# A change to a kernel

A Trainium2 kernel in raw Bass. Each change is traced through the code before it is run; then its result is given, and at the end why.

## The inputs

From the reference program:

~~~python
D_MODEL = 1024
BATCH = 1
SEQ = 256
DEPTH = 2
MEM_LEN = 256
CONV_DIM = 512
CONV_WIDTH = 3
MLA_HEADS = 8
QK_NOPE_DIM = 64
QK_ROPE_DIM = 32
V_HEAD_DIM = 64
Q_RANK = 384
KV_RANK = 256
ROPE_BASE = 10000.0
Q_BLOCK = 128
XATTN_HEADS = 4
XATTN_HEAD_DIM = D_MODEL // XATTN_HEADS
N_EXPERTS = 64
TOP_K = 8
N_GROUPS = 8
TOPK_GROUPS = 4
EXPERT_DIM = 256
SHARED_DIM = 256
ROUTE_SCALE = 2.5
LN_EPS = 1e-5
RMS_EPS = 1e-6
DEEPNORM_ALPHA = (2 * DEPTH) ** 0.25
DEEPNORM_BETA = (8 * DEPTH) ** -0.25
IN_SPLIT_SIZES = (CONV_DIM, CONV_DIM, CONV_DIM, Q_RANK, KV_RANK, QK_ROPE_DIM, D_MODEL, D_MODEL)
IN_DIM = 3 * CONV_DIM + Q_RANK + KV_RANK + QK_ROPE_DIM + 2 * D_MODEL
kernel_name = 'hybrid_conv_mla_memxattn_moe_deepnorm'
~~~

The reference program's inputs, by name, type and shape:

~~~text
x: float32 [1, 256, 1024]
mem: float32 [1, 256, 1024]
positions: int32 [1, 256]
w_in: float32 [2, 1024, 4256]
w_conv: float32 [2, 3, 1, 512]
w_conv_out: float32 [2, 512, 1024]
q_norm: float32 [2, 384]
w_uq: float32 [2, 384, 768]
kv_norm: float32 [2, 256]
w_uk: float32 [2, 256, 512]
w_uv: float32 [2, 256, 512]
w_attn_out: float32 [2, 512, 1024]
w_mix_out: float32 [2, 1024, 1024]
ln1_g: float32 [2, 1024]
ln1_b: float32 [2, 1024]
w_xq: float32 [2, 1024, 1024]
w_xk: float32 [2, 1024, 1024]
w_xv: float32 [2, 1024, 1024]
w_xo: float32 [2, 1024, 1024]
ln2_g: float32 [2, 1024]
ln2_b: float32 [2, 1024]
w_router: float32 [2, 1024, 64]
router_bias: float32 [2, 64]
w_gate: float32 [2, 64, 1024, 256]
w_up: float32 [2, 64, 1024, 256]
w_down: float32 [2, 64, 256, 1024]
ws_gate: float32 [2, 1024, 256]
ws_up: float32 [2, 1024, 256]
ws_down: float32 [2, 256, 1024]
ln3_g: float32 [2, 1024]
ln3_b: float32 [2, 1024]
~~~

## The kernel

This version passes the check below. Parts that the changes do not touch are left out, as marked.

~~~python
from contextlib import ExitStack
import numpy as np
import concourse.bass as bass
from concourse import mybir
ALU = mybir.AluOpType
ACT = mybir.ActivationFunctionType
AX_X = mybir.AxisListType.X
F32 = mybir.dt.float32
F32R = mybir.dt.float32r
I32 = mybir.dt.int32
P = 128
D_MODEL = 1024
SEQ = 256
DEPTH = 2
MEM_LEN = 256
CONV_DIM = 512
CONV_WIDTH = 3
HEADS = 8
NOPE = 64
ROPE = 32
HALF_ROPE = ROPE // 2
QK = NOPE + ROPE
V_DIM = 64
# ... lines 24 to 27 left out
X_DIM = D_MODEL // X_HEADS
EXPERTS = 64
TOP_K = 8
GROUPS = 8
TOP_GROUPS = 4
EXPERT_DIM = 256
# ... lines 34 to 36 left out
ALPHA = (2 * DEPTH) ** 0.25
MLA_SCALE = QK ** -0.5
X_SCALE = X_DIM ** -0.5
TT = SEQ // P
KC = D_MODEL // P
BANK = 512
SLOT = KC * BANK
RING = 6
UNITS = 8
# ... lines 46 to 53 stand in the diff
BODY_PAIRS = 2 * BATCH
BODIES = PAIRS // BODY_PAIRS
FIRST_BANKS = (3, 1, 2)
RING_USES = 3 * BODY_PAIRS // UNITS
PADDED = EXPERTS + 2 * BATCH
MASKED = -1e30
FAR = 1e4
TAKEN = 3e30
IN_B, IN_C, IN_H = 0, CONV_DIM, 2 * CONV_DIM
IN_Q = 3 * CONV_DIM
IN_KV = IN_Q + Q_RANK
# ... lines 65 to 72 left out
WORK = 4
# ... lines 74 to 78 left out
SETUP_USES = 1
BANK_USES = [len(range(b, n_jobs, WORK)) for b in range(WORK)]
def job(stage, i=0):
# ... lines 82 to 84 left out
LOADS = ["xk0", "cq", "ckv_uv", "c", "h", "b", "uq_uk", "ga0", "ga1", "gb0", "gb1", "conv_out", "attn_out",
         "mix0", "mix1", "xk1", "xq0", "xq1", "xv0", "xv1", "xo0", "xo1", "shared", "down_router"]
DENSE_USES = len(LOADS) // RING
# ... lines 88 to 97 left out
def build_trunk(nc, x, mem, positions, w_in, w_conv, w_conv_out, q_norm, w_uq, kv_norm, w_uk, w_uv,
                w_attn_out, w_mix_out, ln1_g, ln1_b, w_xq, w_xk, w_xv, w_xo, ln2_g, ln2_b,
                w_router, router_bias, w_gate, w_up, w_down, ws_gate, ws_up, ws_down, ln3_g, ln3_b, out):
    with ExitStack() as ctx:
        def sb(name, shape, dt=F32):
            return ctx.enter_context(nc.sbuf_tensor(name, shape, dt))
        def sem(name):
            return ctx.enter_context(nc.semaphore(name))
        ring = sb("ring", [P, RING, SLOT])
        memT = sb("memT", [P, KC, MEM_LEN])
# ... lines 108 to 112 left out
        earlier = sb("earlier", [P, P])
        ident_r = sb("ident_r", [P, P], F32R)
# ... lines 115 to 141 left out
        with (nc.sbuf_tensor("X", [P, TT, D_MODEL], F32) as X, nc.sbuf_tensor("XT", [P, KC, SEQ], F32) as XT,
              nc.sbuf_tensor("arena", [P, 20 * 1024], F32) as arena):
# ... lines 144 to 150 left out
        x_lo = sb("x_lo", [P, TT, D_MODEL], F32R)
        x_hi = sb("x_hi", [P, TT, D_MODEL], F32R)
        K = 1024
        KEYS = 2 * K
# ... lines 155 to 176 left out
        S = view(6 * K, HEADS, 3 * P)
# ... lines 178 to 185 left out
        xkT = arena[:, 0:KEYS].rearrange("p (c m) -> p c m", c=KC)
        xkT_own = view(2 * K, KC // 2, MEM_LEN)
        xV_ahead = arena[:, 0:K].rearrange("p (t d) -> p t d", t=TT)
# ... lines 189 to 218 left out
        unit = [ring[:, u, :] if u < RING else ahead[:, u - RING, :] for u in range(UNITS)] + [arena[:, 0:SLOT]]
# ... lines 220 to 226 left out
        work = [ctx.enter_context(nc.psum_tensor(f"work{b}", [P, BANK], F32)) for b in range(WORK)]
        moe_sum = [ctx.enter_context(nc.psum_tensor(f"moe_sum{b}", [P, BANK], F32)) for b in range(4)]
# ... lines 229 to 243 left out
        memory_filled = sem("memory_filled")
        memory_taken = sem("memory_taken")
        slot_loaded = [sem(f"slot_loaded{s}") for s in range(UNITS + 1)]
# ... lines 247 to 251 left out
        x_hi_ready = sem("x_hi_ready")
# ... lines 253 to 280 left out
        gated_ready = sem("gated_ready")
# ... lines 282 to 286 left out
        gather_ready = [sem("gather_ready_a"), sem("gather_ready_b")]
        down_filled = [sem("down_filled_0"), sem("down_filled_1")]
        hi_ready = [sem("hi_ready_0"), sem("hi_ready_1")]
# ... lines 290 to 293 left out
        def alone(eng, s, value):
            eng.wait_ge(s, value)
            eng.sem_inc(passed, 1)
        def ordered(eng, s):
            n, last = [0], [None]
            def step(ins):
                n[0] += 1
                last[0] = (s, n[0])
                return ins.then_inc(s, 1)
            def tell(ins, semaphore, value):
                last[0] = (semaphore, value)
                return ins.then_inc(semaphore, 1)
# ... lines 306 to 308 left out
            def settle():
                if last[0]:
                    eng.wait_ge(*last[0])
# ... lines 312 to 317 left out
        def wait_filled(eng, l, stage, i=0):
            b, n = job(stage, i)
            eng.wait_ge(filled[b], l * BANK_USES[b] + n)
            return work[b]
        def wait_taken(eng, l, stage, count=None, first=0):
            last = {}
            for i in range(first, JOBS[stage] if count is None else first + count):
                b, n = job(stage, i)
                last[b] = n
            for b, n in last.items():
                eng.wait_ge(taken[b], l * BANK_USES[b] + n)
        def in_halves(q, j):
            return q < 3 if j == 0 else q >= BATCH if j is None else False
        def gathers_on(j):
            return j is not None and j < LONG_BODIES - 1
        def in_ring(l, n):
# ... lines 334 to 342 stand in the diff
            if j is None:
                return m % UNITS, m // UNITS + 1
            n = order_of(l, j, m)
            return in_ring(l, n), uses_of(l, n)
        def units_used(u, l, base, body, j):
            if u == UNITS:
                return l * (LONG_ENDS[0] // LONG)
            n = body * RING_USES - l if j is None else base * RING_USES
            return n + (l + 1) * DENSE_USES if u < RING else n + DEPTH
        def snap(eng, value):
# ... lines 353 to 364 stand in the diff
            m2 = mem.rearrange("o s d -> (o s) d")
            sp.sem_inc(slot_loaded[0], 16)
            for t in range(TT):
                sp.dma_start(mem_sb[:, t, :], m2[t * P:(t + 1) * P, :]).then_inc(mem_loaded[t], 16)
            x2 = x.rearrange("o s d -> (o s) d")
            by_feature = {"cq": (IN_Q, Q_RANK), "c": (IN_C, BANK), "h": (IN_H, BANK), "b": (IN_B, BANK),
                          "ga0": (IN_GA, BANK), "ga1": (IN_GA + BANK, BANK),
                          "gb0": (IN_GB, BANK), "gb1": (IN_GB + BANK, BANK)}
            square = {"xk": w_xk, "xq": w_xq, "xv": w_xv}
            def layer_of(w, l):
                return w[bass.ds(l, 1)].rearrange("o k n -> (o k) n")
            def sources(name, l, s):
                if name in by_feature or name[:-1] in square:
                    if name in by_feature:
                        at, n = by_feature[name]
                        w = layer_of(w_in, l)
                    else:
                        n = BANK if l == 0 or name[:-1] == "xq" else BANK // 2
                        at = n * int(name[-1])
                        w = layer_of(square[name[:-1]], l)
                    v = w[:, at:at + n].rearrange("(p k) n -> p k n", k=KC)
                    dst = chunks(s, KC, n)
# ... lines 387 to 395 left out
                if name in ("conv_out", "attn_out"):
                    w = layer_of(w_conv_out if name == "conv_out" else w_attn_out, l)
                    v = w.rearrange("(k p) n -> p k n", p=P)
                    dst = chunks(s, 4, D_MODEL)
                    return [(dst[:, 0:2], v[:, 0:2]), (dst[:, 2:4], v[:, 2:4])]
                if name in ("mix0", "mix1", "xo0", "xo1"):
                    at = BANK * int(name[-1])
                    w = layer_of(w_mix_out if name[:3] == "mix" else w_xo, l)
                    v = w[:, at:at + BANK].rearrange("(k p) n -> p k n", p=P)
                    dst = chunks(s, KC, BANK)
# ... lines 406 to 426 left out
            def load_ln(l, g, b, which):
                sp.wait_ge(ln_applied, l * 3 + which + 1)
                for j, w in ((0, g), (1, b)):
                    sp.dma_start(gb[:, j, :], w[bass.ds(l, 1)].rearrange("o d -> (o d)").partition_broadcast(P)
# ... lines 431 to 434 left out
            def wait_unit_read(m, pairs, halves):
                q, part = divmod(m - UNITS, 3)
                if part == 2:
                    alone(sp, down_filled[1], snap(sp, pairs + (q + 1)))
                else:
                    split = q >= 0 and in_halves(q, None)
# ... lines 441 to 453 stand in the diff
                    split = in_halves(q % BODY_PAIRS, q // BODY_PAIRS)
                    alone(sp, gate_up_done, snap(sp, (base + 1) * (2 * BODY_PAIRS) + (2 * q + (part if split else 1) + 1)))
            more, start = sp.alloc_register("sp_rounds"), sp.alloc_register("sp_start")
            base = 0
            for l in range(DEPTH):
                for n, name in enumerate(LOADS):
                    s = n % RING
                    if n < RING:
                        wait_unit_read(UNITS * RING_USES + s, base * BODY_PAIRS, base * (2 * BODY_PAIRS))
                    else:
                        wait_read(l, n - RING)
                    if name == "xq1":
                        load_ln(l, ln1_g, ln1_b, 0)
                    for i, (dst, src) in enumerate(sources(name, l, s)):
                        if l == 0 and n == 0 and i == 0:
                            sp.dma_start(dst, src).then_inc(first_half_loaded, 16)
                        else:
                            sp.dma_start(dst, src).then_inc(slot_loaded[s], 16)
                    if l == 0 and n == 0:
                        sp.dma_start(X[:, :, :], x2.rearrange("(t p) d -> p t d", p=P)).then_inc(x_loaded, 16)
                load_ln(l, ln2_g, ln2_b, 1)
                def load_unit(m, pair_first, j=None, experts=range(2)):
                    u, (q, part) = place_of(l, m, j)[0], divmod(m, 3)
                    for i in experts:
                        dst = unit[u][:, i * SLOT // 2:(i + 1) * SLOT // 2]
                        if part == 2:
                            dst = dst.rearrange("p (k n) -> p k n", k=2)
                            src = e_down[bass.ds(pair_first + i, 1)].rearrange("o p k d -> (o p) k d")
                        elif in_halves(q, j):
                            dst = dst.rearrange("p (e n) -> p e n", e=2)
                            src = (e_gate, e_up)[i][bass.ds(pair_first, 2), :, part * (KC // 2):(part + 1) * (KC // 2), :
                                                    ].rearrange("e p k f -> p e (k f)")
                        else:
                            dst = dst.rearrange("p (k n) -> p k n", k=KC)
                            src = (e_gate, e_up)[i][bass.ds(pair_first + part, 1)].rearrange("o p k f -> (o p) k f")
                        sp.dma_start(dst, src).then_inc(slot_loaded[u], 16)
                first = [l * EXPERTS + 2 * q for q in range(BODY_PAIRS)]
                for m in (0, 1):
                    wait_read(l, len(LOADS) - RING + m)
# ... lines 493 to 500 left out
                if l > 0:
                    b, n = job("xoT", X_HEADS - 1)
                    alone(sp, filled[b], l * BANK_USES[b] + n)
                    load_unit(UNITS, first[UNITS // 3], 0, (0,))
                for m in (2, 3):
                    wait_read(l, len(LOADS) - RING + m)
                    load_unit(m, first[m // 3], 0)
                load_unit(7, first[2], 0)
                alone(sp, ln_applied, l * 3 + 3)
                load_unit(UNITS, first[UNITS // 3], 0, (1,))
                for m in (4, 5):
                    wait_read(l, len(LOADS) - RING + m)
                    load_unit(m, first[m // 3], 0)
# ... lines 514 to 523 stand in the diff
                    for half in range(2):
                        ks = slice(half * KC // 2, (half + 1) * KC // 2)
                        sp.dma_start(dst[:, ks], src[:, ks]).then_inc(slot_loaded[in_ring(l, n)], 16)
# ... lines 527 to 536 stand in the diff
                sp.reg_mov(start, LONG_BODIES)
                with sp.Fori(0, more) as r:
                    with sp.Fori(start, BODIES) as i:
                        load_body(sp.snap(base + r * BODIES + i), [sp.snap(n) for n in firsts(i)])
                    sp.reg_mov(start, 0)
                    alone(sp, routing_ready, l + 1)
                    sp.reg_load(more, rounds[0:1, bass.ds(l, 1)])
                alone(sp, down_filled[1], snap(sp, (base + LONG_BODIES + 1) * BODY_PAIRS))
                load_ln(l, ln3_g, ln3_b, 2)
                base = sp.value_load(bodies[0:1, l + 1:l + 2], min_val=BODIES * (l + 1), max_val=4 * BODIES * DEPTH)
            out_tiles = out.rearrange("o (t p) d -> p (o t) d", p=P)
            sp.wait_ge(layer_done, 1)
            sp.dma_start(out_tiles[:, 0, :], X[:, 0, :]).then_inc(out_stored, 16)
            for half in range(2):
                cols = slice(half * BANK, (half + 1) * BANK)
                sp.wait_ge(layer_done, half + 2)
                sp.dma_start(out_tiles[:, 1, cols], X[:, 1, cols]).then_inc(out_stored, 16)
            sp.wait_ge(out_stored, 48)
        @block.gpsimd
        def _(pool):
# ... lines 557 to 567 left out
            tell(pool.affine_select(out=ident[:, :], in_=ident[:, :], compare_op=ALU.not_equal, fill=1.0,
                                    base=0, pattern=[[-1, P]], channel_multiplier=1), ident_ready, 1)
            tell(pool.affine_select(out=earlier[:, :], in_=earlier[:, :], compare_op=ALU.is_ge, fill=1.0,
                                    base=0, pattern=[[-1, P]], channel_multiplier=1), consts_ready, 2)
# ... lines 572 to 578 left out
            def inverse_root(dst, src, ready):
                pool.tensor_tensor(dst, src, minus_half[:, :], ALU.pow).then_inc(ready, 1)
            for l in range(DEPTH):
# ... lines 582 to 591 left out
                for c in (0, 2):
                    m = mask[:, c * P:(c + 1) * P]
                    ins = pool.affine_select(out=m, in_=m, compare_op=ALU.is_ge, fill=MASKED,
                                             base=0, pattern=[[-1, P]], channel_multiplier=1)
                    if c == 0:
                        step(ins)
                    else:
                        ins.then_inc(mask_ready, 1)
# ... lines 600 to 602 left out
                def apply_norm(which, t):
# ... lines 604 to 606 left out
                    step(pool.tensor_tensor(X[:, t, :], XN[:, t, :], gb[:, 0, :], ALU.mult))
                    settle()
                    ins = pool.tensor_tensor(X[:, t, :], X[:, t, :], gb[:, 1, :], ALU.add)
                    if t == TT - 1:
                        ins.then_inc(ln_applied, 1)
                    elif which == 1:
                        ins.then_inc(first_applied, 1)
                    else:
                        step(ins)
                for which in range(2):
                    for t in range(TT):
                        root(which, t)
# ... lines 619 to 625 stand in the diff
                if l < DEPTH - 1:
                    for t in range(TT):
                        apply_norm(2, t)
                restart()
        @block.tensor
        def _(pe):
            seen = {}
            def wait_stages(l, *stages):
                last = {}
                for stage in stages:
                    for i in range(JOBS[stage]):
                        b, n = job(stage, i)
# ... lines 638 to 648 left out
            def close_job(mm, stage, i=0):
                mm.then_inc(filled[job(stage, i)[0]], 1)
            def wait_load(uses, name):
                n = LOADS.index(name)
                pe.wait_ge(slot_loaded[n % RING], snap(pe, (uses + (n // RING + 1)) * 32))
                return n % RING
            def accumulate(dst, pairs, arrived=None):
                for k, (a, b) in enumerate(pairs):
                    if arrived:
                        arrived(k)
                    mm = pe.matmul(dst, a, b, start=(k == 0), stop=(k == len(pairs) - 1))
                return mm
            def wait_job(l, stage, i):
                bank, n = job(stage, i)
                if n > seen.get(bank, -1):
                    pe.wait_ge(taken[bank], l * BANK_USES[bank] + n)
# ... lines 665 to 675 left out
            pe.sem_inc(gate_up_done, 2 * BODY_PAIRS)
            pe.sem_inc(down_filled[1], BODY_PAIRS)
            for u in range(RING, UNITS):
                pe.sem_inc(slot_loaded[u], 32 * DEPTH)
# ... lines 680 to 713 left out
            def by_feature(l, stage, i, src, weights, at=0, arrived=None, count=2):
                w = open_job(l, stage, i)
                k = weights.shape[1]
                for m in range(count):
                    cols = slice(at + m * P, at + (m + 1) * P)
# ... lines 719 to 727 left out
            for l in range(DEPTH):
# ... lines 729 to 848 left out
                if l > 0:
                    pe.wait_ge(memory_taken, 2 * AHEAD_UNITS * l)
# ... lines 851 to 861 left out
                def transpose_probs(h):
                    pe.wait_ge(xprobs_ready, l * X_HEADS + (h + 1))
                    w = open_job(l, "xpT", h)
                    for m in range(2):
                        for t in range(TT):
                            at = t * MEM_LEN + m * P
# ... lines 868 to 901 left out
                def share(t, w, part):
                    weights = chunks(slot, KC, EXPERT_DIM, (part // 2) * SLOT // 2)
                    cols = slice((part % 2) * P, (part % 2 + 1) * P)
# ... lines 905 to 933 left out
                    for c in range(2):
                        mm = add_shared(t, half, c)
                mm.then_inc(shared_down, 1)
                def gather(c, bank):
                    dst = work[bank][:, :].rearrange("p (k t s) -> p k t s", t=TT, s=SLOTS)
# ... lines 939 to 945 stand in the diff
                    for k in range(BATCH):
                        mm = pe.transpose(work[bank][:, k * P:(k + 1) * P],
                                          sel_gate[:, k, :, :, :].rearrange("p e t s -> p (e t s)"), ident[:, :])
                    mm.then_inc(gated_filled, 1)
                for b in range(WORK):
                    last = SETUP_USES + max(n for n in range(n_jobs) if n % WORK == b) // WORK + 1
                    if last > seen.get(b, -1):
                        pe.wait_ge(taken[b], l * BANK_USES[b] + last)
                        seen[b] = last
                pe.wait_ge(ident_r_ready, 1)
                pe.wait_ge(x_split_ready, l * TT + TT)
                def gather_first(batch, between=None):
                    pe.wait_ge(sel_ready, snap(pe, batch + (l + 1)))
                    for c in range(KC):
# ... lines 960 to 977 stand in the diff
                        for q, half in order:
                            rows = slice(q * SLOTS, (q + 1) * SLOTS)
                            mm = pe.matmul(moe_sum[2 * (q % TT) + half][:, :], selT[rows, b, k, :],
                                           part[rows, half * BANK:(half + 1) * BANK],
                                           start=False, stop=False, skip_group_check=True)
                    return mm
                def scatter_straight(b, k, pairs):
                    for half in range(2):
                        pe.wait_ge(hi_ready[half], pairs)
                        pe.wait_ge(lo_ready[half], pairs)
                    scatter(b, k, ((0, 0), (1, 0), (2, 1), (3, 1))).then_inc(straight_done, 1)
# ... lines 989 to 995 stand in the diff
                    selections = snap(pe, body * 2 + l)
                    if j is None:
                        pe.wait_ge(gather_ready[0], snap(pe, batch * (KC // 2)))
                        pe.wait_ge(gated_ready, batch)
                        def finish_last():
                            scatter_straight(1, BATCH - 1, pairs)
                            scatter_crossed(1, BATCH - 1, pairs)
                        gather_first(batch, finish_last)
                    for q in range(BODY_PAIRS):
# ... lines 1005 to 1007 left out
                        def wait_unit(m):
                            u, n = place_of(l, m, j)
                            pe.wait_ge(slot_loaded[u], loaded[(u >= RING) + (u >= UNITS)] + 32 * n)
                            return unit[u]
                        halves = in_halves(q, j)
                        arrived = [wait_unit(3 * q + i) for i in range(1 if halves else 2)]
                        for c in range(KC):
                            if halves and c == KC // 2:
                                arrived.append(wait_unit(3 * q + 1))
                            if k == 0:
                                pe.wait_ge(gather_ready[c % 2], (batch + b) * (KC // 2) + (c // 2 + 1))
                            for e in range(2):
# ... lines 1020 to 1024 left out
                                rows = slice(e * TT * SLOTS, (e + 1) * TT * SLOTS)
# ... lines 1026 to 1030 left out
                        if scatters:
                            if k == 1:
                                pe.wait_ge(selT_ready, batch + (b + 1))
                            scatter_straight((b - (k == 0)) % 2, (k - 1) % BATCH, pairs + q)
                        if early:
                            if k == 0:
                                pe.wait_ge(sel_ready, selections + (b + 2))
                            pe.wait_ge(gather_ready[0], (batch + (b + 1)) * (KC // 2) + k)
                            if k == 3:
# ... lines 1040 to 1045 stand in the diff
                        mm.then_inc(hidT_filled, 1)
                        if scatters:
                            scatter_crossed((b - (k == 0)) % 2, (k - 1) % BATCH, pairs + q)
                        pe.wait_ge(hidT_ready, pairs + (q + 1))
                        wd_unit = wait_unit(3 * q + 2)
                        for half in range(2):
                            w = work[1 + half]
                            if half == 1 and early:
                                pe.wait_ge(gather_ready[1], (batch + (b + 1)) * (KC // 2) + (k + 1))
                            for c in range(2):
                                for e in range(2):
                                    rows = slice(e * TT * SLOTS, (e + 1) * TT * SLOTS)
                                    wd = wd_unit.rearrange("p (e k n) -> p e k n", e=2, k=2)
                                    mm = pe.matmul(w[rows, :], hidT[:, c, rows], wd[:, e, c, half * BANK:(half + 1) * BANK],
                                                   start=(c == 0), stop=(c == 1))
                            mm.then_inc(down_filled[half], 1)
                        if k == 2 and early:
                            pe.wait_ge(sel_gate_ready, selections + (b + 2))
                            pe.wait_ge(gather_ready[0], (batch + (b + 1)) * (KC // 2) + (k + 1))
# ... lines 1065 to 1097 stand in the diff
                with pe.Fori(0, more) as r:
                    with pe.Fori(start, BODIES) as i:
                        expert_body(pe.snap(base + r * BODIES + i))
                    pe.reg_mov(start, 0)
                    alone(pe, routing_ready, l + 1)
                    pe.reg_load(more, rounds[0:1, bass.ds(l, 1)])
                done = pe.value_load(bodies[0:1, l + 1:l + 2], min_val=BODIES * (l + 1), max_val=4 * BODIES * DEPTH)
                scatter_straight(1, BATCH - 1, done * BODY_PAIRS)
                scatter_crossed(1, BATCH - 1, done * BODY_PAIRS)
        @block.scalar
        def _(act):
# ... lines 1109 to 1124 left out
            def norm_transposed(l, stage, which):
                for i in (0, 2):
                    w = wait_filled(act, l, stage, i)
                    for c in range(2):
                        k = PAR_LN + 2 * which * KC + 2 * i + c
                        ins = act.activation(XT[:, 2 * i + c, :], w[:, c * SEQ:(c + 1) * SEQ], ACT.Identity,
# ... lines 1131 to 1134 left out
            def tile_transposed(l, stage, which, t):
                w = wait_filled(act, l, stage, 2 * t)
                for c in range(KC // 2):
                    k = PAR_LN + 2 * which * KC + c
                    ins = act.activation(XT[:, c, t * P:(t + 1) * P], w[:, c * P:(c + 1) * P], ACT.Identity,
# ... lines 1140 to 1154 left out
            def take_xk(l, half):
                for i in range(2):
# ... lines 1157 to 1160 left out
                    at = 4 * half + 2 * i
# ... lines 1162 to 1165 left out
            for l in range(DEPTH):
                base = done
# ... lines 1168 to 1201 left out
                def exps(g):
                    act.wait_ge(max_ready, l * 2 + (g + 1))
                    for h in range(4 * g, 4 * g + 4):
                        for t, cols in ((0, slice(0, P)), (1, slice(P, 3 * P))):
                            ins = act.activation(S[:, h, cols], S[:, h, cols], ACT.Exp, scale=MLA_SCALE,
                                                 bias=row_max[:, h, t:t + 1], accum_out=row_sum[:, h, t:t + 1])
                    ins.then_inc(exp_ready, 1)
# ... lines 1209 to 1230 left out
                for h in range(X_HEADS):
                    act.wait_ge(xmax_ready, l * X_HEADS + (h + 1))
                    w = wait_filled(act, l, "xscores", h)
                    for t in range(TT):
                        cols = slice(t * MEM_LEN, (t + 1) * MEM_LEN)
                        ins = act.activation(xS[:, h, cols], w[:, cols], ACT.Exp, scale=X_SCALE,
                                             bias=row_max[:, h, t:t + 1], accum_out=row_sum[:, h, t:t + 1])
                    take(ins, l, "xscores", h)
                for i in range(4):
                    w = wait_filled(act, l, "xv", i)
                    n = BANK if l == 0 else BANK // 2
                    take(act.copy(xV[:, i % 2, (i // 2) * n:(i // 2 + 1) * n], w[:, 0:n]), l, "xv", i)
                for h in range(0, X_HEADS, 2):
                    w = wait_filled(act, l, "xpT", h)
                    take(act.copy(xpT[:, h, :, :], w[:, :].rearrange("p (m t) -> p m t", m=2)), l, "xpT", h)
# ... lines 1246 to 1252 stand in the diff
                act.wait_ge(first_applied, l + 1)
                round_input(0)
                tile_transposed(l, "xT2", 1, 1)
                w = wait_filled(act, l, "router")
                take(act.activation(score, w[:, 0:TT * P].rearrange("p (t e) -> p t e", t=TT)[:, :, 0:EXPERTS], ACT.Sigmoid),
# ... lines 1258 to 1265 left out
                def take_gather(b, c, bank, count):
                    act.wait_ge(gather_filled[c % 2], count)
                    act.copy(gathered(b, c), work[bank][:, :].rearrange("p (k n) -> p k n", k=BATCH)
                             ).then_inc(gather_ready[c % 2], 1)
                def take_gated(bank, count):
                    act.wait_ge(gated_filled, count)
                    act.copy(gated, work[bank][:, :].rearrange("p (k t) -> p k t", k=BATCH)).then_inc(gated_ready, 1)
                def gather_first(batch):
                    for c in range(0, KC, 2):
                        take_gather(0, c, FIRST_BANKS[c % 3], snap(act, batch * (KC // 2) + (c // 2 + 1)))
                        if c == 0:
# ... lines 1277 to 1282 stand in the diff
                    batch = snap(act, body * 2)
                    if j is None:
                        gather_first(batch)
                    for q in range(BODY_PAIRS):
                        b, k = q // BATCH, q % BATCH
                        early = b == 0 or gathers_on(j)
                        act.wait_ge(gate_up_done, halves + 2 * (BODY_PAIRS + q + 1))
                        if k == 3 and early:
                            act.wait_ge(selT_ready, batch + (b + 2))
                            act.wait_ge(slot_gate_ready, batch + (b + 2))
                        act.activation(hid, work[0][:, 0:EXPERT_DIM], ACT.Silu).then_inc(silu_ready, 1)
# ... lines 1294 to 1299 stand in the diff
                                     ).then_inc(hi_ready[half], 1)
                        if k == 2 and early:
                            take_gated(3, batch + (b + 2))
# ... lines 1303 to 1318 stand in the diff
                with act.Fori(0, more) as r:
                    with act.Fori(start, BODIES) as i:
                        expert_body(act.snap(base + r * BODIES + i), None)
                    act.reg_mov(start, 0)
                    alone(act, routing_ready, l + 1)
                    act.reg_load(more, rounds[0:1, bass.ds(l, 1)])
                done = act.value_load(bodies[0:1, l + 1:l + 2], min_val=BODIES * (l + 1), max_val=4 * BODIES * DEPTH)
                normalize(l, 2, range(TT) if l < DEPTH - 1 else (1,))
                restart()
        @block.vector
        def _(dve):
# ... lines 1330 to 1338 left out
            dve.tensor_copy(ident_r[:, :], ident[:, :]).then_inc(ident_r_ready, 1)
# ... lines 1340 to 1342 left out
            for t in range(TT):
                for half in range(2):
                    cols = slice(half * BANK, (half + 1) * BANK)
                    dve.tensor_copy(XN[:, t, cols], X[:, t, cols]).then_inc(norm_ready[half], 1)
# ... lines 1347 to 1369 left out
            def add_and_normalize(l, stage, which, between=None):
# ... lines 1371 to 1376 left out
                for t in range(TT):
                    for half in range(2):
                        if between and t == 1 and half == 1:
                            between()
                        cols = slice(half * BANK, (half + 1) * BANK)
# ... lines 1382 to 1408 left out
                for half in range(2):
                    cols = slice(half * BANK, (half + 1) * BANK)
# ... lines 1411 to 1448 left out
            for l in range(DEPTH):
# ... lines 1450 to 1604 left out
                def share(t):
                    dve.wait_ge(shared_act_ready, l * TT + (t + 1))
                    w = wait_filled(dve, l, "shared", t)
                    cols = slice(t * P, (t + 1) * P)
# ... lines 1609 to 1613 left out
                for t in range(TT):
# ... lines 1615 to 1617 left out
                    rows = slice(t * GROUPS, (t + 1) * GROUPS)
# ... lines 1619 to 1664 left out
                def take_gated(b, count):
                    dve.wait_ge(gated_ready, count)
                    dve.tensor_scalar(selT[:, b, :, :], gated, 0.0, None, ALU.is_gt).then_inc(selT_ready, 1)
                    dve.tensor_reduce(slot_gate[:, b, :], gated, AX_X, ALU.add).then_inc(slot_gate_ready, 1)
                def take_gather(b, c, bank, count):
                    dve.wait_ge(gather_filled[1], count)
                    dve.tensor_copy(gathered(b, c), work[bank][:, :].rearrange("p (k n) -> p k n", k=BATCH)
                                    ).then_inc(gather_ready[1], 1)
                settle()
                build_sel(slice(0, 2 * BATCH))
                build_gated(slice(0, 2 * BATCH), snap(dve, base * 2 + (l + 1)))
                def gather_first(batch):
                    for c in range(1, KC, 2):
                        take_gather(0, c, FIRST_BANKS[c % 3], snap(dve, batch * (KC // 2) + (c // 2 + 1)))
                        if c == 1:
                            take_gated(0, snap(dve, batch + 1))
                gather_first(snap(dve, base * 2))
                then(dve.tensor_scalar(busiest[:, 1:2], busiest[:, 0:1], float(SLOTS), 1.0, ALU.is_gt, ALU.add))
                for n in range(2, P // SLOTS):
                    then(dve.tensor_scalar(busiest[:, 2:3], busiest[:, 0:1], float(n * SLOTS), None, ALU.is_gt))
                    then(dve.tensor_tensor(busiest[:, 1:2], busiest[:, 1:2], busiest[:, 2:3], ALU.add))
                step(dve.tensor_copy(rounds[:, l:l + 1], busiest[0:1, 1:2]))
# ... lines 1687 to 1691 left out
                def expert_body(body, i, j):
                    pairs = snap(dve, body * BODY_PAIRS)
                    batch = snap(dve, body * 2)
# ... lines 1695 to 1700 left out
                    for q in range(BODY_PAIRS):
                        b, k = q // BATCH, q % BATCH
                        early = b == 0 or gathers_on(j)
                        if k == 0:
                            dve.wait_ge(gather_filled[1], (batch + (b + 1)) * (KC // 2))
                            build_sel(upcoming[b])
                            dve.wait_ge(slot_gate_ready, batch + (b + 1))
                        dve.wait_ge(silu_ready, pairs + (q + 1))
# ... lines 1709 to 1711 left out
                        dve.wait_ge(hidT_filled, pairs + (q + 1))
# ... lines 1713 to 1716 left out
                        for half in range(2):
                            cols = slice(half * BANK, (half + 1) * BANK)
                            dve.wait_ge(hi_ready[half], pairs + (q + 1))
# ... lines 1720 to 1728 left out
                with dve.Fori(0, more) as r:
# ... lines 1730 to 1732 left out
                    dve.wait_ge(sel_gate_ready, (base + (r + 1) * BODIES) * 2 + (l + 1))
# ... lines 1734 to 1738 left out
                dve.wait_ge(scattered, done * BODY_PAIRS)
# ... lines 1740 to 1744 left out
def kernel(**inputs):
# ... lines 1746 to 1751 left out
    for name in _INS:
        a = _np.ascontiguousarray(inputs[name])
        arrays[f"in_{name}"] = a
        args.append(nc.dram_tensor(f"in_{name}", a.shape, _mybir.dt.from_np(a.dtype), kind="ExternalInput").ap())
    args.append(nc.dram_tensor("out_0", inputs["x"].shape, _mybir.dt.float32, kind="ExternalOutput").ap())
# ... lines 1757 to 1759 left out
~~~

## The check

Each version is built for the chip and then run in the instruction-level simulator with its race detector on. The run must end, and the outputs must be finite and agree with the reference within bounds. A version can fail by a data race, a semaphore race, a deadlock, NaN or inf, wrong values, a read of memory that it has not written, or a refusal by the build. The simulator fills memory that was never written with NaN and refuses most reads of bytes that still belong to an earlier tile. The race detector takes semaphore waits and drains, with what follows from them, as order. Queue order serves between TensorE's matmuls and transposes, except in the row-tile case below; on another engine it does not order a compute instruction's write after an earlier compute instruction's read, whatever the distance. It also counts as data races, when nothing orders them, two engines on one PSUM bank and 32-partition quadrant, reads included; two matmuls from different row tiles of one tiling mode into one bank and quadrant; and two Pool instructions in which different Q7 cores both read or both write the same 16 partitions, the cores being counted from each operand's start partition. A wait on an engine's compute instruction covers its earlier compute instructions. Most reads of SBUF or PSUM bytes last written under another tensor's name are refused, padding included.

## Change 1, to the kernel above

~~~diff
--- before.py
+++ after.py
@@ -46,8 +46,9 @@
 LONG = UNITS + 1
 LONG_BODIES = 3
 LONG_ENDS = (26, 72)
-AHEAD_AT = 2
-AHEAD_UNITS = 2
+AHEAD_BODY = LONG_BODIES - 1
+AHEAD_ORDER = (62, 69)
+AHEAD_UNITS = len(AHEAD_ORDER)
 SLOTS = 32
 PAIRS = EXPERTS // 2
 BATCH = 4
@@ -334,9 +335,12 @@
             return n % LONG if n < LONG_ENDS[l] else (n - LONG_ENDS[l]) % UNITS
         def order_of(l, j, m):
             n = j * 3 * BODY_PAIRS + m
-            return n + AHEAD_UNITS if l < DEPTH - 1 and j >= AHEAD_AT else n
-        def ahead_order(i):
-            return AHEAD_AT * 3 * BODY_PAIRS + i
+            if l < DEPTH - 1:
+                for at in AHEAD_ORDER:
+                    n += n >= at
+            return n
+        def unit_at(l, n):
+            return n - sum(at < n for at in AHEAD_ORDER) if l < DEPTH - 1 else n
         def uses_of(l, n):
             return sum(in_ring(l, i) == in_ring(l, n) for i in range(n + 1))
         def place_of(l, m, j):
@@ -353,12 +357,6 @@
             return value if isinstance(value, int) else eng.snap(value)
         def chunks(slot, k, n, at=0):
             return ring[:, slot, at:at + k * n].rearrange("p (k n) -> p k n", k=k)
-        def in_chunks(x, t):
-            return x[:, t, :].rearrange("p (q c) -> p c q", c=KC)
-        def in_rows(x, t):
-            return x[:, t, :].rearrange("p (c q) -> p q c", c=KC)
-        def by_chunk(x, t):
-            return x[:, t, :].rearrange("p (c q) -> p c q", c=KC)
         block = ctx.enter_context(nc.Block())
         @block.sync
         def _(sp):
@@ -441,13 +439,10 @@
                     alone(sp, gate_up_done, snap(sp, halves + (2 * q + (part if split else 1) + 1)))
             def wait_place_read(l, n, base):
                 last = max(i for i in range(n) if in_ring(l, i) == in_ring(l, n))
-                for i in range(AHEAD_UNITS):
-                    if l < DEPTH - 1 and last == ahead_order(i):
-                        alone(sp, memory_filled, 2 * i + 2)
-                        return
-                if l < DEPTH - 1 and last > ahead_order(0):
-                    last -= AHEAD_UNITS
-                q, part = divmod(last, 3)
+                if l < DEPTH - 1 and last in AHEAD_ORDER:
+                    alone(sp, memory_filled, 2 * AHEAD_ORDER.index(last) + 2)
+                    return
+                q, part = divmod(unit_at(l, last), 3)
                 if part == 2:
                     alone(sp, down_filled[1], snap(sp, (base + 1) * BODY_PAIRS + (q + 1)))
                 else:
@@ -514,10 +509,15 @@
                 def load_body(body, pair_firsts):
                     pairs, halves = snap(sp, (body + 1) * BODY_PAIRS), snap(sp, (body + 1) * (2 * BODY_PAIRS))
                     for m in range(UNITS * RING_USES):
-                        wait_unit_read(m, pairs, halves)
+                        n = LONG_BODIES * 3 * BODY_PAIRS + (AHEAD_UNITS if l < DEPTH - 1 else 0) + m - UNITS
+                        held = l < DEPTH - 1 and n in AHEAD_ORDER
+                        if held:
+                            alone(sp, memory_filled, 2 * AHEAD_UNITS)
+                        last = m if held else max(m, UNITS + unit_at(l, n) - LONG_BODIES * 3 * BODY_PAIRS)
+                        wait_unit_read(last if m < UNITS else m, pairs, halves)
                         load_unit(m, pair_firsts[m // 3])
                 def load_ahead(i, w):
-                    n = ahead_order(i)
+                    n = AHEAD_ORDER[i]
                     wait_place_read(l, n, base)
                     dst = unit[in_ring(l, n)].rearrange("p (k n) -> p k n", k=KC)
                     src = layer_of(w, l + 1)[:, BANK:2 * BANK].rearrange("(p k) n -> p k n", k=KC)
@@ -527,10 +527,10 @@
                 def firsts(i):
                     return [l * EXPERTS + i * (2 * BODY_PAIRS) + 2 * q for q in range(BODY_PAIRS)]
                 for j in range(LONG_BODIES):
-                    if j == AHEAD_AT and l < DEPTH - 1:
-                        load_ahead(0, w_xk)
-                        load_ahead(1, w_xv)
                     for m in range(0 if j else LONG, UNITS * RING_USES):
+                        if l < DEPTH - 1 and order_of(l, j, m) - 1 in AHEAD_ORDER:
+                            i = AHEAD_ORDER.index(order_of(l, j, m) - 1)
+                            load_ahead(i, (w_xk, w_xv)[i])
                         wait_place_read(l, order_of(l, j, m), base)
                         load_unit(m, firsts(j)[m // 3], j)
                 sp.reg_mov(more, 1)
@@ -619,7 +619,7 @@
                         apply_norm(which, t)
                 for t in range(TT):
                     pool.wait_ge(x_hi_ready, l * TT + (t + 1))
-                    pool.tensor_tensor(by_chunk(x_lo, t), in_chunks(X, t), by_chunk(x_hi, t).bitcast(F32),
+                    pool.tensor_tensor(x_lo[:, t, :], X[:, t, :], x_hi[:, t, :].bitcast(F32),
                                        ALU.subtract).then_inc(x_split_ready, 1)
                 for t in range(TT):
                     root(2, t)
@@ -939,7 +939,7 @@
                     for t in range(TT):
                         src = sel[:, :, :, t, :].rearrange("p k e s -> p (k e) s")
                         for part in (x_hi, x_lo):
-                            mm = pe.matmul(dst[:, :, t, :], part[:, t, c * P:(c + 1) * P], src,
+                            mm = pe.matmul(dst[:, :, t, :], part[:, t, c::KC], src,
                                            start=(part is x_hi), stop=(part is x_lo))
                     mm.then_inc(gather_filled[c % 2], 1)
                 def transpose_gated(bank):
@@ -960,18 +960,17 @@
                         if c >= 3:
                             pe.wait_ge(gather_ready[(c - 3) % 2], snap(pe, batch * (KC // 2) + ((c - 3) // 2 + 1)))
                         gather(c, FIRST_BANKS[c % 3])
-                        if c == 0 and between:
-                            between()
                         if c == 1:
                             pe.wait_ge(sel_gate_ready, snap(pe, batch + (l + 1)))
                             transpose_gated(0)
+                        if c == 3 and between:
+                            between()
                     pe.wait_ge(gated_ready, snap(pe, batch + 1))
                 gather_first(snap(pe, base * 2))
                 def add_input(i):
                     t, half = i // 2, i % 2
                     for part in (x_hi, x_lo):
-                        rows = in_rows(part, t)[:, half * (BANK // KC):(half + 1) * (BANK // KC), :]
-                        pe.matmul(moe_sum[i][:, :].rearrange("p (q c) -> p q c", c=KC), ident_r[:, :], rows,
+                        pe.matmul(moe_sum[i][:, :], ident_r[:, :], part[:, t, half * BANK:(half + 1) * BANK],
                                   start=False, stop=False, skip_group_check=True)
                 def scatter(b, k, order):
                     for part in (out_hi, out_lo):
@@ -989,7 +988,27 @@
                 def scatter_crossed(b, k, pairs):
                     pe.wait_ge(straight_done, pairs)
                     scatter(b, k, ((2, 0), (3, 0), (0, 1), (1, 1))).then_inc(scattered, 1)
+                def memory_ahead(job):
+                    i, part = job // 2, job % 2
+                    u, n = in_ring(l, AHEAD_ORDER[i]), uses_of(l, AHEAD_ORDER[i])
+                    pe.wait_ge(slot_loaded[u], ((DENSE_USES if u < RING else DEPTH) + n) * 32)
+                    weights = unit[u].rearrange("p (k n) -> p k n", k=KC)
+                    if job:
+                        pe.wait_ge(memory_taken, job)
+                    else:
+                        pe.wait_ge(gather_ready[0], ((AHEAD_BODY + 1) * 2) * (KC // 2))
+                    if i == 0:
+                        for m in range(2):
+                            cols = slice((2 * part + m) * P, (2 * part + m + 1) * P)
+                            mm = accumulate(work[3][:, m * SEQ:(m + 1) * SEQ],
+                                            [(weights[:, c, cols], memT[:, c, :]) for c in range(KC)])
+                    else:
+                        mm = accumulate(work[3][:, :], [(memT[:, c, part * P:(part + 1) * P], weights[:, c, :])
+                                                        for c in range(KC)])
+                    mm.then_inc(memory_filled, 1)
                 def expert_body(body, j=None):
+                    if j is None and l < DEPTH - 1:
+                        pe.wait_ge(memory_taken, 2 * AHEAD_UNITS)
                     loaded = [snap(pe, units_used(u, l, base, body, j) * 32) for u in (0, RING, UNITS)]
                     pairs = snap(pe, body * BODY_PAIRS)
                     batch = snap(pe, body * 2)
@@ -1040,6 +1059,8 @@
                                 pe.wait_ge(gated_ready, batch + (b + 2))
                             gather(2 * k, 3)
                             gather(2 * k + 1, 2)
+                        if l < DEPTH - 1 and j == AHEAD_BODY and b == 1:
+                            memory_ahead(k)
                         pe.wait_ge(hid_ready, pairs + (q + 1))
                         for c in range(2):
                             mm = pe.transpose(work[0][:, c * P:(c + 1) * P], hid[:, c::2], ident[:, :])
@@ -1065,33 +1086,7 @@
                             transpose_gated(3)
                         if j == 0 and q >= BODY_PAIRS - 4:
                             add_input(q - (BODY_PAIRS - 4))
-                def memory_ahead():
-                    weights = []
-                    for i in range(AHEAD_UNITS):
-                        u, n = in_ring(l, ahead_order(i)), uses_of(l, ahead_order(i))
-                        credit = DENSE_USES if u < RING else DEPTH
-                        pe.wait_ge(slot_loaded[u], (credit + n) * 32)
-                        weights.append(unit[u].rearrange("p (k n) -> p k n", k=KC))
-                        for part in range(2):
-                            bank = (0, 3)[part]
-                            if i == 0 and bank == 3:
-                                pe.wait_ge(gather_ready[0], (base + AHEAD_AT) * 2 * (KC // 2) + KC // 2)
-                            if i == 1:
-                                pe.wait_ge(memory_taken, part + 1)
-                            if i == 0:
-                                for m in range(2):
-                                    cols = slice((2 * part + m) * P, (2 * part + m + 1) * P)
-                                    mm = accumulate(work[bank][:, m * SEQ:(m + 1) * SEQ],
-                                                    [(weights[0][:, c, cols], memT[:, c, :]) for c in range(KC)])
-                            else:
-                                mm = accumulate(work[bank][:, :],
-                                                [(memT[:, c, part * P:(part + 1) * P], weights[1][:, c, :])
-                                                 for c in range(KC)])
-                            mm.then_inc(memory_filled, 1)
-                    pe.wait_ge(memory_taken, 2 * AHEAD_UNITS)
                 for j in range(LONG_BODIES):
-                    if j == AHEAD_AT and l < DEPTH - 1:
-                        memory_ahead()
                     expert_body(snap(pe, base + j), j)
                 pe.reg_mov(more, 1)
                 pe.reg_mov(start, LONG_BODIES)
@@ -1246,7 +1241,7 @@
                     w = wait_filled(act, l, "xoT", h)
                     take(act.copy(xoT[:, 2 * h:2 * h + 2, :], w[:, :].rearrange("p (m t) -> p m t", m=2)), l, "xoT", h)
                 def round_input(t):
-                    act.copy(by_chunk(x_hi, t), in_chunks(X, t)).then_inc(x_hi_ready, 1)
+                    act.copy(x_hi[:, t, :], X[:, t, :]).then_inc(x_hi_ready, 1)
                 normalize(l, 1, (0,))
                 tile_transposed(l, "xT2", 1, 0)
                 normalize(l, 1, (1,))
@@ -1277,6 +1272,14 @@
                             take_gated(0, snap(act, batch + 1))
                     act.wait_ge(selT_ready, snap(act, batch + 1))
                     act.wait_ge(slot_gate_ready, snap(act, batch + 1))
+                def take_memory(i):
+                    act.wait_ge(memory_filled, i + 1)
+                    if i < 2:
+                        ins = act.copy(xkT[:, KC // 2 + 2 * i:KC // 2 + 2 * i + 2, :],
+                                       work[3][:, :].rearrange("p (m t) -> p m t", m=2))
+                    else:
+                        ins = act.copy(xV_ahead[:, i - 2, :], work[3][:, :])
+                    ins.then_inc(memory_taken, 1)
                 def expert_body(body, j):
                     pairs = snap(act, body * BODY_PAIRS)
                     halves = snap(act, body * (2 * BODY_PAIRS))
@@ -1294,6 +1297,8 @@
                         if early:
                             for i in range(2):
                                 take_gather(1 - b, 2 * k + i, 3 - i, (batch + (b + 1)) * (KC // 2) + (k + 1))
+                        if l < DEPTH - 1 and j == AHEAD_BODY and b == 1:
+                            take_memory(k)
                         for half in range(2):
                             act.wait_ge(down_filled[half], pairs + (q + 1 + BODY_PAIRS * half))
                             act.copy(out_hi[:, half * BANK:(half + 1) * BANK], work[1 + half][:, :]
@@ -1303,16 +1308,6 @@
                 gather_first(snap(act, base * 2))
                 with act.Fori(0, LONG_BODIES - 1) as i:
                     expert_body(act.snap(base + i), 0)
-                if l < DEPTH - 1:
-                    for i in range(2 * AHEAD_UNITS):
-                        act.wait_ge(memory_filled, i + 1)
-                        w = work[(0, 3)[i % 2]][:, :]
-                        if i < 2:
-                            ins = act.copy(xkT[:, KC // 2 + 2 * i:KC // 2 + 2 * i + 2, :],
-                                           w.rearrange("p (m t) -> p m t", m=2))
-                        else:
-                            ins = act.copy(xV_ahead[:, i - 2, :], w)
-                        ins.then_inc(memory_taken, 1)
                 expert_body(snap(act, base + (LONG_BODIES - 1)), LONG_BODIES - 1)
                 act.reg_mov(more, 1)
                 act.reg_mov(start, LONG_BODIES)
~~~

### Trace

1. The hunks, in order.
   - Constants: AHEAD_AT goes. AHEAD_BODY = 2, AHEAD_ORDER = (62, 69) and AHEAD_UNITS = 2 come in.
   - `order_of`, `unit_at`: numbering of ring places in layer 0.
   - `in_chunks`, `in_rows`, `by_chunk` are removed.
   - `wait_place_read`: waits on memory_filled, gate_up_done, down_filled[1].
   - `load_body`: waits for the first eight units of a rolled body. `load_ahead` and its call site move.
   - Pool: x_lo is stored in natural column order.
   - PE `gather`: operand `part[:, t, c::KC]`.
   - PE `gather_first`: `between()` moves from after c == 0 to after c == 3. `add_input` uses plain slices.
   - PE `memory_ahead(job)`: one job per pair in body 2, b == 1, bank work[3]. A memory_taken wait starts the rolled bodies, and the old block is removed.
   - ACT: x_hi in natural order; `take_memory` inside the body; old loop removed.

2. Numbering. BODY_PAIRS = 8, so a body has 24 units. In layer 0 unit 61 stays at 61, 62 goes to 63, 67 to 68, 68 to 70 and 71 to 73. `unit_at` inverts: 63→62, 68→67, 70→68, 73→71. Places: in_ring(62) = 36 % 8 = 4, in_ring(69) = 43 % 8 = 3. The total is 74 places and (74−26) % 8 = 0, so the rolled body starts in slot 0. Slot 4 is used by n = 54, 62, 70; slot 3 by 61, 69. The numbering is consistent.

3. Can the SP and PE block each other in body 2? Place 62 waits for n = 54, unit 54, pair 18 (q = 2): met before q = 4. Places 63 to 68 wait for units 55 to 60, pairs 18 to 20. Place 69 waits for unit 61, pair 20's gate/up. Place 70 (unit 68, the down weights of q = 6) waits for memory_filled ≥ 2, which job 1 gives at q = 5. The gate/up of q = 5 needs units 63, 64 at places 64, 65, already issued. Job 2 at q = 6 needs place 69, issued before 70. No cycle.

4. Rolled-body loads. `n = 66 + m`: m = 0 waits for index 8 + 65 − 72 = 1, m = 1 for 2, m = 2 for 3. m = 3 is held: memory_filled ≥ 4, then index 3. m = 4..7 wait for themselves. These name units 65, 66, 67, then 68..71, the last users of slots 0..2 and 4..7; slot 3's last user is the ahead load, covered by memory_filled ≥ 4. In later rolled bodies the waits are one unit stricter, but units 16..23 of the previous body are all loaded by then, so nothing blocks. In layer 1, n = 64 + m gives index m. Load counts on a slot after three bodies: 3 + 6 = 9 = body·RING_USES with body = 3, which `units_used` expects.

5. Bank work[3] in body 2. `early` is false for b == 1, since `j < LONG_BODIES - 1` fails for j = 2. Job 0 waits gather_ready[0] ≥ 6·4 = 24. Batches gathered by then: 0; 1 and 2 in body 0; 3 and 4 in body 1; 5 in body 2, b == 0. Six batches of 4 make 24, and the last increment follows ACT's copy of `gather(6, 3)`. Jobs 1 to 3 wait memory_taken 1, 2, 3, incremented by `take_memory` on ACT. ACT takes job k after Silu of the same q. PE issues job k before `pe.wait_ge(hid_ready, ...)`, so ACT's wait is always reachable. This closes.

6. The x layout. Formerly chunk c, position q held X[q·8 + c]. Now `c::KC` picks columns c, c+8, …, the same 128 values. `add_input` formerly unpermuted to natural order; now `half * BANK:(half + 1) * BANK` is natural already. Pool subtracts SBUF from SBUF. Every printed reader agrees.

7. The move of `between()`. In a rolled body, `between` is `finish_last`, which runs `scatter_straight(1, BATCH - 1, pairs)`, and that contains `pe.wait_ge(hi_ready[half], pairs)` and `pe.wait_ge(lo_ready[half], pairs)` for both halves. FIRST_BANKS = (3, 1, 2). In the old order: gather 0 into bank 3, then these waits, then gather 1 into bank 1 and gather 2 into bank 2. In the new order: gather 0 into bank 3, gather 1 into bank 1, gated transpose into bank 0, gather 2 into bank 2, gather 3 into bank 3, and only then the waits.

8. Who uses banks 1 and 2 just before? The last pair of body 2 (q = 7) ends with down matmuls, `w = work[1 + half]`, then `mm.then_inc(down_filled[half], 1)`. ACT then does `act.wait_ge(down_filled[half], ...)` and `act.copy(out_hi[...], work[1 + half][:, :]).then_inc(hi_ready[half], 1)`. DVE waits hi_ready for its own low part; its read lines are left out. So is there another wait on PE that covers ACT's read of work[1] before `gather(1, 1)`?

9. PE's waits between the down matmuls of q = 7 and `gather(1, 1)` in body 3, layer 0 (batch = 6, pairs = 24):
   - `memory_taken` ≥ 4: incremented by `take_memory(3)`, which in ACT's queue stands before the q = 7 out_hi copies. A wait covers earlier instructions, not later ones.
   - gather_ready[0] ≥ 24: reached in body 2, b == 0.
   - gated_ready ≥ 6: the sixth gated batch is taken at k == 2, b == 0 of body 2.
   - sel_ready ≥ batch + l + 1 = 7. In gathering bodies the same count, `selections + (b + 2)` with b = 1, is awaited at k == 0, so `build_sel(upcoming[b])` at q = 4 supplies it. That is before the last pair.
   - In `gather_first`, the gather_ready wait applies only for `c >= 3`; sel_gate_ready comes after gather 1.
   - Tail of body 2: `if k == 2 and early` and `if j == 0` are both false at q = 7.
   None follows hi_ready ≥ 24.

10. Does anything indirect cover it? slot_loaded waits come later, in the q loop. The loop head uses only registers. `gather` itself, printed whole, has matmuls only. So PE's write of work[1] in gather 1, and of work[2] in gather 2, is unordered against ACT's reads of the same banks. The Trainium skill's PSUM page says a TensorE write and a ScalarE read on one bank and quadrant at once raise PSUM_COLLISION and corrupt data, and asks for a semaphore guard by bank. `gather(1, 1)` writes the whole bank over 128 partitions. The detector counts the missing order itself, whatever the timing. Body 3 always runs: `more` is 1, start is 3, BODIES is 4.

11. Remaining place: layer 1 has the same sequence in its rolled body, with the same gap. The initial `gather_first(snap(pe, base * 2))` has no `between` and is preceded by the waits on all four banks' `taken`, so it is fine.

12. Weighing. Ring numbering, the ahead loads and work[3] all close. The moved `between()` removes the only guard of banks 1 and 2 against the readers of the last pair. It is met on every schedule at body 3 of layer 0, before any output comparison. Forecast: a data race on work[1] (then work[2]) between the PE gather and the ACT out_hi copy.

Verdict before the run: it fails with a data race (chance of passing: 5 in 100).

### Result

The version failed with a data race.

~~~text
PsumBankConflict: PSUM bank conflict (core 0): Activation READ(work1) and the earlier PE WRITE(work1) both use PSUM bank 1, partitions 0-31, and nothing orders them: the earlier instruction is PE instruction #2137 and engine Activation is only synchronized with PE instructions through #2125.
Prior Instruction I-4471 :  PE Matmult out=[dt.float32@work1_set+32:[[512, 128], [64, 8], [1, 32]]] in=[dt.float32r@sel_set+32:[[512, 128], [64, 8], [1, 32]], dt.float32r@x_lo_set+1025:[[2048, 128], [8, 128]]] start_tensor_calc=False stop_tensor_calc=True tile_size=(128, 128) tile_position=(0, 0)  update:S[gather_filled_b]++1
Current Instruction I-8977 : ACT TensorCopy wait:S[down_filled_0]>=24 out=[dt.float32r@out_hi_set:[[1024, 128], [1, 512]]] in=[dt.float32@work1_set:[[512, 128], [1, 512]]]  update:S[hi_ready_0]++1
~~~

## Trying a fix

Steps 7 to 10 found this fault. PE #2137 is `gather(1, 1)` in body 3: `x_lo_set+1025` is t = 1, c = 1. ACT's `S[down_filled_0]>=24` is body 2's q = 7 copy, 16 + 8. A repair can supply the hi and lo waits before banks 1 and 2; the old place of `between()` does so for both layers.

~~~diff
--- before.py
+++ after.py
@@ -961,9 +961,9 @@
                             pe.wait_ge(gather_ready[(c - 3) % 2], snap(pe, batch * (KC // 2) + ((c - 3) // 2 + 1)))
                         gather(c, FIRST_BANKS[c % 3])
+                        if c == 0 and between:
+                            between()
                         if c == 1:
                             pe.wait_ge(sel_gate_ready, snap(pe, batch + (l + 1)))
                             transpose_gated(0)
-                        if c == 3 and between:
-                            between()
                     pe.wait_ge(gated_ready, snap(pe, batch + 1))
                 gather_first(snap(pe, base * 2))
~~~

After `gather(0, 3)`, `finish_last` waits for `hi_ready` and `lo_ready` of both halves, so the reads of banks 1 and 2 precede gathers 1 and 2. Gather 0 touches only bank 3, which `memory_taken` ≥ 4 has freed. No count or space total changes, and ACT and DVE need nothing from gather 1 to finish the last pair. The remaining risk is a fault in the ring numbering, the ahead loads or left-out lines that the race hid. Chance of passing: 89 in 100.

The patched version passed the check.

The pass confirms that the restored waits close the reported race, and no hidden fault showed; the patched version was not run on a chip. The patch cures the fault and gives up the later place of `between()`: gathers 1 to 3 again follow `finish_last`. The forecast's "which `memory_taken` ≥ 4 has freed" holds for layer 0's first rolled body; in the other rolled bodies the `gather_ready[0]` wait before `gather_first` frees bank 3. What it says of DVE rests partly on left-out lines.

## Why change 1 failed

The deciding rule comes from the message and from the Trainium skill's PSUM page, which wants semaphore guards by bank and quadrant. Before the change, only gather 0, into bank 3, preceded the `hi_ready` and `lo_ready` waits, so they stood between the readers of banks 1 and 2 and the next gathers. A chip is exposed too: the gather can replace down products not yet copied, or raise `PSUM_COLLISION`.

The trace in hindsight. The forecast before the first run was right, and by the real cause. Steps 7 to 10 decided it: the move of `between()`, then the search of PE's waits between the last down matmuls and `gather(1, 1)`. The recount agrees: `gather_ready[0]` 6·4 = 24, `sel_ready` 6 + 1 = 7, places 62 and 69 in slots 4 and 3.

The ring and work[3] steps are supported by the patched version's pass, on the simulator only. The failing run stopped before the layer 1 gap of step 11; the patch covers it by the same lines. DVE's reads of banks 1 and 2 rest on left-out lines.

To carry over. When semaphore waits, here inside a callback, are moved to after PSUM writes on PE, list the banks and quadrants now written before them. For each, find a PE wait, or an order that follows from one, that covers the last earlier access there by each other engine.
